# Transformer trunk with FFN, spatial-gating and compressed-attention layers in split precision

A Trainium2 kernel in Tile, and a series of changes to it. Each change is traced through the code, then its result is given.

The kernel runs four gated feed-forward layers, one spatial-gating layer and one three-branch attention layer on a 512-token, 1024-wide activation. The `Stream` class brings weight units in by DMA on the sync queue, and in the products with these units each operand is split into a rounded `hi` and a remainder `lo`, so one product is three matmuls into a PSUM bank. In `nsa`, a loop over 32 blocks emits `score` for block i and `value` for block i - `LAG`, with query projections mixed in as filler. Intermediates share 24 slabs of 512 columns, and PSUM is divided into tags A, B, C and D with 4, 2, 1 and 1 banks. The framework derives the semaphores from reads and writes of tiles, and a tile waits for its slot until an earlier tile of its tag has had its last reader.

## The inputs

The reference program's inputs, by name, type and shape:

~~~text
x: float32 [1, 512, 1024]
rel_table: float32 [32, 16]
ln_g: float32 [2, 3, 1024]
ln_b: float32 [2, 3, 1024]
ffn_w1: float32 [2, 2, 1024, 2816]
ffn_w3: float32 [2, 2, 1024, 2816]
ffn_w2: float32 [2, 2, 2816, 1024]
sgu_w_in: float32 [1, 1024, 4096]
sgu_ln_g: float32 [1, 2048]
sgu_ln_b: float32 [1, 2048]
sgu_w_s: float32 [1, 8, 128, 128]
sgu_b_s: float32 [1, 8, 128]
sgu_w_out: float32 [1, 2048, 1024]
kv_w: float32 [1024, 1536]
cmp_pe: float32 [2, 32, 64]
cmp_w1: float32 [2, 2048, 256]
cmp_b1: float32 [2, 256]
cmp_w2: float32 [2, 256, 64]
nsa_w_qg: float32 [1, 1024, 1072]
nsa_w_o: float32 [1, 1024, 1024]
~~~

## The kernel

This version passes the check below. Parts that the changes do not touch are left out, as marked.

~~~python
import itertools
import math
from contextlib import ExitStack
import concourse.bass as bass
import concourse.tile as tile
from concourse import mybir
from concourse.masks import make_identity
from concourse._compat import with_exitstack
F32 = mybir.dt.float32
F32R = mybir.dt.float32r
AF = mybir.ActivationFunctionType
ALU = mybir.AluOpType
PSUM = bass.MemoryType.PSUM
DRAM = bass.MemoryType.DRAM
P = 128
S = 512
D = 1024
NT = S // P
KD = D // P
FFN = 2816
NF = FFN // P
SGU_HALF = 2048
NSG = SGU_HALF // P
HEADS = 16
GROUPS = 4
HG = 4
DH = 64
NCMP = 31
PHI = 256
ALPHA = (2.0 * 2) ** 0.25
EPS = 1e-5
EPS_RES = EPS / (ALPHA * ALPHA)
NEG = -1e30
NREV = 640
NB = 5
NRAW = 3
NSUM = 4
NSLAB = 24
NPLAIN = 2
TAIL = 4
NLOC = 2
WARM = 9
LAG = 3
FILL0 = (3, 3, 3, 3, 2, 2, 0, 0)
FILL = (2, 2, 2, 2, 2, 2, 2, 2)
TAGS = ("AA", "AA", "BB", "CD")
TURN = "BBD"
NK = 1
NU = 4
@with_exitstack
def trunk_kernel(
    ctx: ExitStack,
    tc: tile.TileContext,
    x_tok: bass.AP,
    x_feat: bass.AP,
    wall: bass.AP,
    lnp: bass.AP,
    sgu_ln: bass.AP,
# ... lines 59 to 67 left out
):
    nc = tc.nc
    pool = lambda name, bufs, **kw: ctx.enter_context(tc.tile_pool(name=name, bufs=bufs, **kw))
    const = pool("const", 1)
    stream = pool("stream", NB)
    slabs = pool("slabs", 1)
    small = pool("small", 6)
    psum = pool("psum", 4, space=PSUM)
    dram = pool("dram", 1, space=DRAM)
    def bank(tag, name):
        return psum.tile([P, 512], F32, tag=tag, name=name, bufs={"A": 4, "B": 2, "C": 1, "D": 1}[tag])
    ident = const.tile([P, P], F32, name="ident")
    make_identity(nc, ident)
    half_neg = const.tile([P, 1], F32, name="half_neg")
    nc.vector.memset(half_neg, -0.5)
    x_sb = const.tile([P, NT, D], F32, name="x_sb")
    xhi = const.tile([P, 4, 4, 256], F32R, name="xhi")
    xlo = const.tile([P, 4, 4, 256], F32R, name="xlo")
    def slab(name):
        return slabs.tile([P, S], F32, tag="slab", name=name, bufs=NSLAB)
    def feat_rows(x, k, c0=0, c1=S):
        kb = k // 4
        if c1 - c0 == S:
            return x[:, kb::2, k % 4, :]
        j = c0 // 256
        return x[:, kb + 2 * j, k % 4, c0 - 256 * j:c1 - 256 * j]
    def split(hi, lo, src, sub=nc.vector):
        nc.scalar.activation(hi, src, AF.Copy)
        sub.tensor_tensor(lo, src, hi.bitcast(F32), op=ALU.subtract)
    class Stream:
        def __init__(self):
            self.unit = 0
            self.loads, self.jobs = [], []
            self.loaded, self.room, self.flip = 0, {0: NRAW, 1: NRAW, 2: NSUM}, 0
            self.cut = self.taken = self.freed = self.ring = 0
            self.raws, self.units, self.local, self.sums = {}, {}, {}, {}
            self.sums_pool, self.spare = None, []
        def loads_of(self, n, local=False, back=0):
            first = len(self.loads)
            at = self.unit - back
            for u in range(at, at + n):
                self.loads.append((u, 2 if local else self.flip))
                self.flip ^= not local
            self.unit = max(self.unit, at + n)
            return list(range(first, first + n))
        def plan(self, n):
            self.jobs += [("unit", i) for i in self.loads_of(n)]
        def plan_double(self):
            a, _, b, _ = self.loads_of(4)
            self.jobs += [("first", a), ("first", b), ("sum24", a), ("sum24", b), ("sum31", a), ("sum31", b),
                          ("last", a, b)]
        def plan_chunk(self):
            p11, p12 = self.loads_of(2), self.loads_of(2)
            p21, p22 = zip(*(self.loads_of(2, local=True) for _ in range(2)))
            again = [self.loads_of(1, back=3)[0], self.loads_of(1, back=1)[0]]
            each = lambda kind, of: [(kind, i) for i in of]
            self.jobs += each("keep", p11) + each("keep", p12)
            self.jobs += [("s2", *of) for of in zip(p11, p12, p21, p22)]
            self.jobs += each("unit", p22) + each("unit", p21) + each("unit", p12) + each("unit", again)
        def load(self, n=None):
            while self.loaded < (n or len(self.loads)):
                i = self.loaded
                u, kind = self.loads[i]
                if not self.room[kind] or (kind == 2 and self.sums_pool is None):
                    return
                self.room[kind] -= 1
                if kind == 2:
                    raw = self.sums_pool.tile([P, 1024], F32, tag="sum", name=f"raw{i}", bufs=NSUM)
                else:
                    raw = stream.tile([P, 1024], F32, tag=f"raw{kind}", name=f"raw{i}", bufs=NRAW)
                self.raws[i] = raw
                self.loaded += 1
                if i >= 2:
                    nc.sync.dma_start(raw, wall[u])
        def retire(self, i):
            del self.raws[i]
            self.room[self.loads[i][1]] += 1
        def mark(self, first, n, pool):
            for i in range(first, first + n):
                assert i >= self.cut
                self.local[i] = pool, n
        def prepare(self, i, hi, lo):
            kind, *of = self.jobs[i]
            u = of[0]
# ... lines 152 to 181 left out
        def new_sums(self):
            return [self.sums_pool.tile([P, 1024], F32, tag="sum", name=f"sum{n}", bufs=NSUM) for n in (31, 24)]
        def pump(self, n=NB):
            while self.cut < len(self.jobs) and (self.cut in self.local or self.ring < n):
                i = self.cut
                self.load()
                if i in self.local:
                    src, bufs = self.local[i]
                else:
                    src, bufs = stream, NB
                    self.ring += 1
                hi = src.tile([P, 1024], F32R, tag="whi", name=f"whi{i}", bufs=bufs)
                lo = src.tile([P, 1024], F32R, tag="wlo", name=f"wlo{i}", bufs=bufs)
                self.prepare(i, hi, lo)
                self.units[i] = (hi, lo)
                self.cut += 1
                self.load()
        def take(self):
            i = self.taken
            self.taken += 1
            return self.units.pop(i)
        def free(self, n=1):
            for _ in range(n):
                if self.freed not in self.local:
                    self.ring -= 1
                self.freed += 1
            self.pump()
    ws = Stream()
    def three(ps, pairs, first, last):
        n = len(pairs)
        for i, ((ah, al), (bh, bl)) in enumerate(pairs):
            nc.tensor.matmul(ps, ah, bh, start=first and i == 0, stop=False)
            nc.tensor.matmul(ps, ah, bl, start=False, stop=False)
            nc.tensor.matmul(ps, al, bh, start=False, stop=last and i == n - 1)
    def feat(ps, w, c0=0, c1=S):
        hi = w[0].rearrange("p (k m) -> p k m", k=KD)
        lo = w[1].rearrange("p (k m) -> p k m", k=KD)
        out = ps[:, c0:c1]
        if c1 - c0 == S:
            out = out.rearrange("p (j n) -> p j n", j=2)
        three(out, [((hi[:, k, :], lo[:, k, :]), (feat_rows(xhi, k, c0, c1), feat_rows(xlo, k, c0, c1)))
                    for k in range(KD)], True, True)
    def halves(name):
        units = [ws.take() for _ in range(4)]
        pss = [bank("A", name) for _ in range(4)]
        for c0 in (0, 256):
            for w, ps in zip(units, pss):
                feat(ps, w, c0, c0 + 256)
                if c0:
                    ws.free()
        return pss
    def tokmajor(ps, units, t):
        c0, c1 = t * P, (t + 1) * P
        for u, (hi, lo) in enumerate(units):
            h2 = hi.rearrange("p (k m) -> p k m", k=2)
            l2 = lo.rearrange("p (k m) -> p k m", k=2)
            three(ps, [((feat_rows(xhi, 2 * u + k, c0, c1), feat_rows(xlo, 2 * u + k, c0, c1)),
                        (h2[:, k, :], l2[:, k, :])) for k in range(2)], u == 0, u == 3)
    def rstd_of(var, eps):
        ve = small.tile([P, 1], F32, tag="ve", name="ve")
        nc.vector.tensor_scalar(ve, var, eps, None, op0=ALU.add)
        rs = small.tile([P, 1], F32, tag="rs", name="rs")
        nc.gpsimd.tensor_tensor(rs, ve, half_neg, op=ALU.pow)
        return rs
    def load_ln(src):
        gb = []
        for i in range(4):
            t = slab(f"gb{i}")
            nc.sync.dma_start(t, bass.AP(tensor=src.tensor, offset=src.offset + i * 512, ap=[[0, P], [1, 512]]))
            gb.append(t)
        return gb
    kept = {}
    def ln_tile(t, acc, c, gb, last, keep):
        st = small.tile([P, 2, 6], F32, tag="st", name="st")
# ... lines 256 to 260 left out
        mv = small.tile([P, 2], F32, tag="mv", name="mv")
# ... lines 262 to 274 left out
        for h in range(2):
# ... lines 276 to 282 left out
            if keep:
                x = slab(f"xf{t}{h}")
                nc.scalar.activation(x, pt, AF.Copy)
                kept[b, t % 2] = x.rearrange("p (k m) -> p k m", k=4)
    def down(n, rows, c, src, own=None, last=False, keep=False):
        acc = [[bank(TAGS[t][h], f"acc{t}{h}") for h in range(2)] for t in range(NT)]
        def step(t, j, a, w, halves=(0, 1)):
            s, e = j == 0, j == n - 1
            ahi, alo = a(t)
            for i, (st, mv) in enumerate(((ahi, w[0]), (ahi, w[1]), (alo, w[0]))):
                for h in halves:
                    nc.tensor.matmul(acc[t][h], st, mv[:, h * 512:(h + 1) * 512], start=s and i == 0,
                                     stop=e and i == 2)
# ... lines 296 to 317 left out
    def early_row(tile):
        hi, lo = (slab("s0").bitcast(F32R) for _ in range(2))
        split(hi, lo, tile)
        return hi, lo
    def split_rows(pool, tiles, first):
        def rows(j):
            if j == 0:
                hi, lo = first
            else:
                hi = pool.tile([P, S], F32R, tag="shi", name="shi", bufs=TAIL + 2)
                lo = pool.tile([P, S], F32R, tag="slo", name="slo", bufs=TAIL + 2)
                split(hi, lo, tiles[j])
            return lambda t: (hi[:, t * P:(t + 1) * P], lo[:, t * P:(t + 1) * P])
        return rows
    def plan_ffn():
        ws.plan(2 * NPLAIN)
        for _ in range((NF - NPLAIN) // 2):
            ws.plan_double()
        ws.plan(NF)
    def plan_sgu():
        ws.plan(4)
        ws.plan_chunk()
        ws.plan_chunk()
        ws.plan(2)
        ws.plan_double()
        ws.plan_double()
        ws.plan(2 + NSG)
    def combos(x, fp, own=False):
        new = lambda n: [fp.tile([P, 4, 256], F32R, tag=f"x{n}{h}", name=f"x{n}{h}", bufs=1) for h in ("hi", "lo")]
# ... lines 347 to 374 left out
        def product(ps, w, b, start):
            for k in range(4):
                for i, (st, mv) in enumerate(((0, 0), (0, 1), (1, 0))):
                    nc.tensor.matmul(ps, w[st][:, k, :], b[mv][:, k, :], start=start and k == 0 and i == 0,
                                     stop=k == 3 and i == 2, skip_group_check=True)
# ... lines 380 to 407 left out
    def blocks_of(t1, t2, t3):
        blk = lambda b: (xhi[:, b], xlo[:, b])
        return dict(b11=blk(0), b21=blk(1), b22=blk(3), t1=t1, t2=t2, t3=t3, t4=blk(2))
    def ffn(idx, last=False, first=False, keep=False):
        hts = []
        def gate(f, pa, pb):
            h = slab(f"h{f}")
            nc.scalar.activation(h, pa, AF.Silu)
            nc.vector.tensor_tensor(h, h, pb, op=ALU.mult)
            hts.append(h)
        with tc.tile_pool(name=f"up{idx}", bufs=2, reuse_waits="tile") as fp:
            ws.sums_pool = fp
            ws.spare.append(ws.new_sums())
            if not first:
                pss = halves("pab")
                x32 = lambda b, e: kept.pop((b, e))
                t1, t2, t3, t4 = combos(x32, fp)
                gate(0, pss[0], pss[1])
                gate(1, pss[2], pss[3])
            else:
                for f in range(2):
                    ps2 = []
                    for _ in range(2):
                        ps = bank("A", "pab")
                        feat(ps, ws.take())
                        ws.free()
                        ps2.append(ps)
                    gate(f, *ps2)
                x32 = lambda b, e: xf[:, 4 * (b % 2):4 * (b % 2) + 4, 256 * (b // 2) + e * P:256 * (b // 2) + e * P + P]
                t1, t2, t3, t4 = combos(x32, fp)
            for f in t4:
                f()
            x = blocks_of(t1, t2, t3)
            def gated(_):
                tmp = fp.tile([P, 768], F32, tag="tmp", name="tmp", bufs=4)
                h = slab(f"h{len(hts)}")
                hts.append(h)
                def first_half(ps):
                    nc.scalar.activation(h[:, :256], ps, AF.Silu, scale=-1.0)
                    nc.vector.tensor_tensor(h, h, tmp[:, :512], op=ALU.mult)
                return (tmp[:, :512], tmp[:, 512:],
                        lambda: nc.scalar.activation(h[:, 256:], tmp[:, 512:], AF.Silu, scale=-1.0), first_half)
            while len(hts) < NF:
                double(x, gated)
                if first and len(hts) == 4:
                    for t in range(NT):
                        nc.sync.dma_start(x_sb[:, t, :], x_tok[t])
            ws.sums_pool = None
        with tc.tile_pool(name=f"dn{idx}", bufs=2, reuse_waits="tile") as fp:
            down(NF, split_rows(fp, hts, early_row(hts[0])), 0.5 / ALPHA, lnp[idx], fp, last, keep)
    def sgu(idx):
        us = [None] * NSG
        with tc.tile_pool(name="sgu", bufs=2, reuse_waits="tile") as sp:
# ... lines 461 to 465 left out
            wst = sp.tile([P, 8, P], F32, tag="wst", name="wst", bufs=1)
# ... lines 467 to 470 left out
            bst = sp.tile([P, 8, P], F32, tag="bst", name="bst", bufs=1)
            nc.sync.dma_start(bst, bass.AP(tensor=b_s.tensor, offset=b_s.offset, ap=[[0, P], [1, 8 * P]]))
            gb = sp.tile([P, 2, NSG], F32, tag="gb", name="gbf", bufs=1)
# ... lines 474 to 476 left out
            stats = sp.tile([P, NT, 4, 6], F32, tag="stats", name="stats", bufs=1)
# ... lines 478 to 489 left out
            def new(c, t):
                v[c][t] = slab(f"v{c}{t}")
                return v[c][t]
            def done(c, t, src, scale=1.0):
                nc.scalar.activation(v[c][t], src, AF.Gelu, scale=scale)
                nc.vector.bn_stats(stats[:, t, c, :], v[c][t])
            def plus(c, t, ps):
                nc.vector.tensor_tensor(v[c][t], v[c][t], ps, op=ALU.add)
# ... lines 498 to 526 left out
            ones = small.tile([P, P], F32, tag="ones", name="ones", bufs=1)
# ... lines 528 to 534 left out
            for t in range(NT):
                mv = small.tile([P, 2], F32, tag="mvv", name="mvv", bufs=NT)
                nc.vector.bn_aggr(mv, stats[:, t, :, :])
                rs = rstd_of(mv[:, 1:2], EPS)
                nb = small.tile([P, 1], F32, tag="nb", name="nb", bufs=NT)
                nc.vector.scalar_tensor_tensor(nb, mv[:, 0:1], -1.0, rs, op0=ALU.mult, op1=ALU.mult)
                mvs.append((rs, nb))
            def normal(c):
                for t in range(NT):
                    nc.scalar.activation(v[c][t], v[c][t], AF.Identity, scale=mvs[t][0], bias=mvs[t][1])
            def mixed(j, m):
# ... lines 546 to 550 left out
                b = sp.tile([P, P], F32, tag="b", name="b")
# ... lines 552 to 557 left out
            def mix(j):
                m = mixed(j, sp.tile([P, S], F32, tag="m", name="m", bufs=1))
                nc.vector.tensor_tensor(us[j], us[j], m, op=ALU.mult)
            def plain(j):
                ps = bank("A", "pu")
                feat(ps, ws.take())
                ws.free()
                us[j] = slab(f"u{j}")
                nc.scalar.activation(us[j], ps, AF.Gelu)
            def pair(j):
                def out(s):
                    a, b = us[j + 2 * s], us[j + 2 * s + 1] = slab(f"u{j + 2 * s}"), slab(f"u{j + 2 * s + 1}")
                    def first_half(ps):
                        nc.scalar.activation(b[:, :256], ps, AF.Gelu, scale=-1.0)
                        nc.scalar.activation(a, a, AF.Gelu)
                    return a, b[:, 256:], lambda: nc.scalar.activation(b[:, 256:], b[:, 256:], AF.Gelu,
                                                                       scale=-1.0), first_half
                double(x, out)
# ... lines 576 to 595 left out
        with tc.tile_pool(name="dnsgu", bufs=2, reuse_waits="tile") as sp:
            down(NSG, split_rows(sp, us, first), 1.0 / ALPHA, lnp[idx], sp, keep=True)
    v_dr = dram.tile([P, NT, 1024], F32, name="v_dr")
    k_dr = dram.tile([2, 2, 2, P, S], F32, name="k_dr")
    rev_dr = dram.tile([HEADS, NREV], F32, name="rev_dr")
    skew_dr = [dram.tile([P, NREV], F32, name=f"skew_dr{h}") for h in range(HEADS)]
    kc, vc = [], []
    def rel_bias(kp):
        rl = small.tile([32, HEADS], F32, tag="rl", name="rl", bufs=1)
        nc.sync.dma_start(rl, rel)
        oh = kp.tile([P, D], F32, tag="cw", name="oh", bufs=4)
# ... lines 607 to 609 left out
        rv = kp.tile([P, D], F32, tag="cw", name="rv", bufs=4)
# ... lines 611 to 617 left out
    def shared_kv():
        kvc = pool("kvc", 1)
        kc.extend(kvc.tile([P, GROUPS, 32], F32R, name=f"kc{i}") for i in range(2))
        vc.append(kvc.tile([P, GROUPS, 2, DH], F32R, name="vc"))
        with tc.tile_pool(name="kv", bufs=2, reuse_waits="tile") as kp:
            pe = kp.tile([P, 2, 2, 16], F32, tag="pe", name="pe", bufs=1)
            nc.sync.dma_start(pe, cmp_pe)
            b1 = kp.tile([P, 2, 2], F32, tag="b1", name="b1", bufs=1)
            nc.sync.dma_start(b1, cmp_b1)
            w2 = kp.tile([P, 2, 2, P], F32, tag="w2", name="w2", bufs=1)
# ... lines 628 to 630 left out
            for t in range(NT):
                ps = bank("A", "pv")
                tokmajor(ps, us, t)
                vv = kp.tile([P, 8, 2, DH], F32R, tag="vv", name="vv")
# ... lines 635 to 639 left out
            for kv in range(2):
                fl = kp.tile([P, 16, GROUPS, NCMP], F32, tag="fl", name="fl")
                fls.append(fl)
                for gp in range(2):
# ... lines 644 to 646 left out
                    for e in range(2):
                        r = slice(e * DH, e * DH + DH)
                        for par in range(2):
                            src = ps[r, :].rearrange("p (n j b) -> p b j n", j=8, b=2)[:, par]
                            o = slice(par * DH, par * DH + DH)
                            for jh in range(2):
                                nc.vector.tensor_tensor(
                                    fl[o, 8 * jh:8 * jh + 8, 2 * gp + e, :], src[:, :, jh:jh + NCMP],
                                    pe[r, kv, par, 8 * jh:8 * jh + 8].unsqueeze(2).to_broadcast([DH, 8, NCMP]),
                                    op=ALU.add)
            for br in range(2):
                for gp in range(2):
# ... lines 659 to 661 left out
                    hi = kp.tile([P, 512], F32R, tag="hi", name="khi")
                    lo = kp.tile([P, 512], F32R, tag="lo", name="klo")
                    split(hi, lo, ps)
                    nc.sync.dma_start(k_dr[br, gp, 0], hi.bitcast(F32))
                    nc.sync.dma_start(k_dr[br, gp, 1], lo.bitcast(F32))
            NC4 = GROUPS * NCMP
            for kv in range(2):
                flat = fls[kv].rearrange("p j g n -> p j (g n)")
                pss = [bank("B", "ph"), bank("B", "ph")]
                for q in range(4):
                    cw = kp.tile([P, D], F32, tag="cw", name="cw", bufs=4)
                    nc.sync.dma_start(cw, cmp_w1[kv, q])
                    cv = cw.rearrange("p (j m) -> p j m", j=4)
                    for j in range(4):
                        for m in range(2):
                            nc.tensor.matmul(pss[m][:, :NC4], cv[:, j, m * P:(m + 1) * P], flat[:, 4 * q + j, :],
                                             start=q == 0 and j == 0, stop=q == 3 and j == 3)
                hid = []
                for m in range(2):
                    hd = kp.tile([P, NC4], F32, tag="hd", name="hd", bufs=4)
                    nc.scalar.activation(hd, pss[m][:, :NC4], AF.Gelu, bias=b1[:, kv, m:m + 1])
                    hid.append(hd)
                ps = bank("C", "pc2")
                if kv == 0:
                    for m in range(2):
                        nc.tensor.matmul(ps[:, :NC4], w2[:, 0, m, :], hid[m], start=m == 0, stop=m == 1)
                    pv = ps[:, :NC4].rearrange("p (g n) -> p g n", g=GROUPS)
                    for d, c in ((slice(0, NCMP), slice(0, NCMP)), (slice(NCMP, 32), slice(NCMP - 1, NCMP))):
                        split(kc[0][:, :, d], kc[1][:, :, d], pv[:, :, c])
                else:
                    for g in range(GROUPS):
                        for m in range(2):
                            nc.tensor.matmul(ps[:NCMP, g * DH:(g + 1) * DH], hid[m][:, g * NCMP:(g + 1) * NCMP],
                                             w2[:, 1, m, 0:DH], start=m == 0, stop=m == 1)
                    split(vc[0][:NCMP, :, 0, :], vc[0][:NCMP, :, 1, :],
                          ps[:NCMP, :GROUPS * DH].rearrange("p (g d) -> p g d", g=GROUPS))
    def nsa(idx):
        with tc.tile_pool(name="nsa", bufs=2, reuse_waits="tile") as ap:
            qs = [None] * HEADS
            def queries(j, ps):
                for e in range(2):
                    r, o = slice(e * DH, e * DH + DH), slice(DH - e * DH, P - e * DH)
                    q = ap.tile([P, S], F32R, tag="qs", name=f"qs{2 * j + e}", bufs=8)
                    nc.scalar.activation(q[r, :], ps[r, :], AF.Copy, scale=DH ** -0.5)
                    nc.vector.scalar_tensor_tensor(q[o, :], ps[r, :], DH ** -0.5, q[r, :].bitcast(F32),
                                                   op0=ALU.mult, op1=ALU.subtract)
                    qs[2 * j + e] = q
            us = [ws.take() for _ in range(3)]
            pss = [bank("A", "pq") for _ in range(3)]
            for c0 in (0, 256):
                for u, ps in zip(us, pss):
                    feat(ps, u, c0, c0 + 256)
            ws.free(3)
            gt = slab("gt")
            nc.scalar.activation(gt, pss[0], AF.Copy)
            pg = bank("B", "pgt")
            for t in range(NT):
                nc.tensor.transpose(pg[:, t * P:(t + 1) * P], gt[:, t * P:(t + 1) * P], ident)
            gates = ap.tile([P, 3, HEADS, NT], F32, tag="gates", name="gates", bufs=1)
            nc.scalar.activation(gates.rearrange("p b h t -> p t h b"),
                                 pg.rearrange("p (t c) -> p t c", t=NT)[:, :, :3 * HEADS]
                                 .rearrange("p t (h b) -> p t h b", b=3), AF.Exp, scale=-1.0)
            nc.vector.tensor_scalar(gates, gates, 1.0, 1.0e37, op0=ALU.add, op1=ALU.min)
            nc.vector.reciprocal(gates, gates)
            nc.gpsimd.affine_select(gates[:, 0, :, 0], gates[:, 0, :, 0], pattern=[[0, HEADS]],
                                    compare_op=ALU.is_ge, fill=0.0, base=-31, channel_multiplier=1)
            queries(0, pss[1])
            queries(1, pss[2])
            env = {}
            def load_group(g):
                gp, r0 = g // 2, (g % 2) * DH
                ks, vt, ub = [], [], []
                for hh in range(HG):
                    u = slab("u")
                    sk = skew_dr[g * HG + hh][:, :]
                    nc.sync.dma_start(u, bass.AP(tensor=sk.tensor, offset=sk.offset + P - 1,
                                                 ap=[[NREV - 1, P], [1, S]]))
                    ub.append(u)
                for br in range(2):
                    kk = []
                    for hl in range(2):
                        k = ap.tile([P, 32 * (1 - br) + S], F32R, tag=f"k{br}{hl}", name=f"k{br}{hl}", bufs=NK)
                        if br == 0:
                            nc.gpsimd.tensor_copy(k[:, :32], kc[hl][:, g, :].bitcast(F32))
                        for half in range(2):
                            nc.sync.dma_start(k[half * DH:half * DH + DH, 32 * (1 - br):].bitcast(F32),
                                              k_dr[br, gp, hl, r0:r0 + DH, :])
                        kk.append(k)
                    ks.append(kk)
                    v = ap.tile([P, NT, P], F32R, tag=f"v{br}", name=f"v{br}", bufs=2)
                    c0 = (br * GROUPS + g) * P
                    nc.sync.dma_start(v.bitcast(F32), v_dr[:, :, c0:c0 + P])
                    vt.append(v)
                env[g] = ks, vt, ub
            def stats():
                return (small.tile([P, HG], F32, tag="mn", name="mn"), small.tile([P, HG], F32, tag="sm", name="sm"))
            def inverse(sm):
                rc = small.tile([P, HG], F32, tag="rc", name="rc")
                nc.vector.reciprocal(rc, sm)
                return rc
            def score(g, qt, br, store):
                ks, vt, ub = env[g]
                qc = slice(qt * P, (qt + 1) * P)
                nk, ni = (qt + 1) * P, 8 * qt + 7
                j0 = 384 - P * qt + 31
                cmp = br == 1
                joint = cmp and 32 + nk <= S
                c0 = 32 if cmp else 0
                mn, sm = stats()
                pr = []
                if cmp:
                    mnc, smc = stats()
                    pc = ap.tile([P, HG, 32], F32, tag="pc", name="pc", bufs=3)
                    if not joint:
                        psc = bank("A", "psc")
                def head(hh):
                    q = qs[g * HG + hh]
                    ps = bank("A", "pss")
                    for i in range(2):
                        k = ks[br - 1][i]
                        if joint:
                            nc.tensor.matmul(ps[:, :32 + nk], q[:, qc], k[:, :32 + nk], start=i == 0, stop=i == 1)
                        else:
                            nc.tensor.matmul(ps[:, :nk], q[:, qc], k[:, c0:c0 + nk], start=i == 0, stop=i == 1)
                            if cmp:
                                nc.tensor.matmul(psc[:, hh * 32:hh * 32 + 32], q[:, qc], k[:, :32],
                                                 start=i == 0, stop=i == 1)
                    p = slab("p")
                    m0 = 32 if joint else 0
                    nc.vector.tensor_tensor_reduce(
                        out=p[:, :nk], in0=ps[:, m0:m0 + nk], in1=ub[hh][:, S - nk:S], op0=ALU.add, op1=ALU.min,
                        scale=-1.0, scalar=3.0e38, accum_out=mn[:, hh:hh + 1])
                    nc.scalar.activation(p[:, :nk], p[:, :nk], AF.Exp, bias=mn[:, hh:hh + 1], scale=-1.0,
                                         accum_out=sm[:, hh:hh + 1])
                    pr.append(p)
                    if cmp:
                        src = ps[:, :ni] if joint else psc[:, hh * 32:hh * 32 + ni]
                        nc.vector.tensor_tensor_reduce(
                            out=pc[:, hh, :ni], in0=src, in1=ub[hh][:, j0:j0 + 16 * (ni - 1) + 1:16], op0=ALU.add,
                            op1=ALU.min, scale=-1.0, scalar=3.0e38, accum_out=mnc[:, hh:hh + 1])
                    if hh < HG - 1:
                        return
                    rc = inverse(sm)
                    for i in range(HG):
                        h = g * HG + i
                        nc.gpsimd.tensor_scalar(pr[i][:, :nk], pr[i][:, :nk], rc[:, i:i + 1],
                                                gates[:, br, h, qt:qt + 1], op0=ALU.mult, op1=ALU.mult)
                    if cmp:
                        nc.gpsimd.tensor_tensor(pc[:, :, :ni], pc[:, :, :ni],
                                                mnc.unsqueeze(2).to_broadcast([P, HG, ni]), op=ALU.subtract)
                        nc.scalar.activation(pc[:, :, :ni], pc[:, :, :ni], AF.Exp, scale=-1.0)
                        nc.vector.tensor_reduce(smc, pc[:, :, :ni], axis=mybir.AxisListType.X, op=ALU.add)
                        rc = inverse(smc)
                        sc = small.tile([P, HG], F32, tag="sc", name="sc")
                        nc.gpsimd.tensor_tensor(sc, rc, gates[:, 0, g * HG:(g + 1) * HG, qt], op=ALU.mult)
                        nc.gpsimd.tensor_tensor(pc[:, :, :ni], pc[:, :, :ni],
                                                sc.unsqueeze(2).to_broadcast([P, HG, ni]), op=ALU.mult)
                    store[g, qt, br] = pr, pc if cmp else None
                return [lambda hh=hh: head(hh) for hh in range(HG)]
            po_of = {}
            turns = itertools.cycle(TURN)
            outs = []
            def o_rows(x, g, qt):
                b, k, c = g // 2 + 2 * (qt // 2), 2 * (g % 2), (qt % 2) * P
                return x[:, b, k:k + 2, c:c + P]
            def flush(g, qt):
                po = po_of.pop((g, qt))
                qc = slice(qt * P, (qt + 1) * P)
                ol = slab("ol")[:DH, :]
                nc.scalar.activation(ol, po[DH:P, :], AF.Copy)
                o = ap.tile([P, 2, P], F32, tag="o", name="o", bufs=13)
                view = lambda a: a.rearrange("p (j e q) -> p j e q", j=2, e=2)
                for e in range(2):
                    nc.vector.tensor_tensor(o[e * DH:e * DH + DH], view(po[0:DH, :])[:, :, e, :],
                                            view(ol)[:, :, e, :], op=ALU.add)
                outs.append((g, qt, o))
                if g == GROUPS - 1:
                    for g_, qc_, o_ in outs:
                        split(o_rows(xhi, g_, qc_), o_rows(xlo, g_, qc_), o_, nc.gpsimd)
                    outs.clear()
            def value(g, qt, br, store):
                if br == 1:
                    po_of[g, qt] = bank("C", "po")
                po = po_of[g, qt]
                pr, pc = store.pop((g, qt, br))
                ni = 8 * qt + 7
                pts = {}
                def turn(kb):
                    n = ni if kb < 0 else P
                    pt = bank(next(turns), "pt")
                    for hh in range(HG):
                        src = pc[:, hh, :n] if kb < 0 else pr[hh][:, kb * P:(kb + 1) * P]
                        nc.tensor.transpose(pt[:n, hh * P:(hh + 1) * P], src, ident)
                    th = ap.tile([P, S], F32R, tag="th", name="th")
                    tl = ap.tile([P, S], F32R, tag="tl", name="tl")
                    split(th[:n, :], tl[:n, :], pt[:n, :])
                    pts[kb] = th[:n, :], tl[:n, :]
                def add(kb):
                    first, last = br == 1 and kb < 0, br == 2 and kb == qt
                    th, tl = pts.pop(kb)
                    v = vc[0][:ni, g].rearrange("p h d -> p (h d)") if kb < 0 else env[g][1][br - 1][:, kb, :]
                    nc.tensor.matmul(po, v, th, start=first, stop=False)
                    nc.tensor.matmul(po, v, tl, start=False, stop=last)
                    if last:
                        flush(g, qt)
                lo = -1 if br == 1 else 0
                steps = [lambda: turn(lo)]
                steps += [lambda kb=kb: (turn(kb), add(kb - 1)) for kb in range(lo + 1, qt + 1)]
                steps.append(lambda: add(qt))
                return steps
            def fill(j):
                hold = {}
                def step(k):
                    if k == 0:
                        hold["ps"], hold["w"] = bank("A", "pq"), ws.take()
                    hi, lo = (w.rearrange("p (k m) -> p k m", k=KD) for w in hold["w"])
                    three(hold["ps"].rearrange("p (j n) -> p j n", j=2),
                          [((hi[:, k, :], lo[:, k, :]), (feat_rows(xhi, k), feat_rows(xlo, k)))],
                          k == 0, k == KD - 1)
                    if k == KD - 1:
                        ws.free()
                        queries(j, hold["ps"])
                return [lambda k=k: step(k) for k in range(KD)]
            def merge(*lists):
                order = sorted(((i + 0.5) / len(l), li, i) for li, l in enumerate(lists) for i in range(len(l)))
                for _, li, i in order:
                    lists[li][i]()
            blocks = [(g, qt, br) for g in range(GROUPS) for qt in range(NT) for br in (1, 2)]
            store = {}
            filler = {}
            for g in range(GROUPS - 1):
                steps = fill(2 * g + 2) + fill(2 * g + 3)
                at = 0
                for i in range(8):
                    n = (FILL0 if g == 0 else FILL)[i]
                    filler[8 * g + i] = steps[at:at + n]
                    at += n
            load_group(0)
            for i in range(len(blocks) + LAG):
                lists = []
                if i < len(blocks):
                    lists.append(score(*blocks[i], store))
                if i >= LAG:
                    lists.append(value(*blocks[i - LAG], store))
                if filler.get(i):
                    lists.append(filler[i])
                merge(*lists)
                if i % 8 == 3 and i // 8 < GROUPS - 1:
                    load_group(i // 8 + 1)
            rows = lambda j: lambda t: tuple(feat_rows(x, j, t * P, (t + 1) * P) for x in (xhi, xlo))
            down(KD, rows, 1.0 / ALPHA, lnp[idx], keep=True)
    xf = x_sb.rearrange("p t (e c) -> p (t e) c", e=2)
    zero = slab("zero").bitcast(mybir.dt.bfloat16)[:, :S]
    nc.vector.memset(zero, 0.0)
    idle = bank("D", "idle")
    for _ in range(WARM):
        nc.tensor.matmul(idle, zero[:, :P], zero, start=True, stop=True)
    plan_ffn()
    plan_sgu()
    plan_ffn()
    ws.plan(12)
    plan_ffn()
    ws.plan(9 + KD)
    plan_ffn()
    assert ws.unit == wall.shape[0]
    ws.load(3)
    def first_unit(i, h):
        sl = slice(h * 512, (h + 1) * 512)
        nc.sync.dma_start(ws.raws[i][:, sl], wall[i][:, sl])
    def first_x(k):
        nc.sync.dma_start(xf[:, k, :], x_feat[k])
    first_unit(0, 0)
    first_x(0)
    first_x(1)
    first_unit(1, 0)
    first_x(2)
    first_x(3)
    first_unit(0, 1)
    first_x(4)
    first_unit(1, 1)
    for k in range(5, KD):
        first_x(k)
    ws.pump(1)
    def split_x(k):
        split(feat_rows(xhi, k), feat_rows(xlo, k), xf[:, k, :].rearrange("p (j n) -> p j n", j=2))
    for k in range(2):
        split_x(k)
    ws.pump(2)
    for k in range(2, KD):
        split_x(k)
    ws.pump()
    ffn(0, first=True, keep=True)
    sgu(1)
    ffn(2, keep=True)
    shared_kv()
    ffn(3)
    nsa(4)
    ffn(5, last=True)
def _buckets():
    import numpy as np
    n = np.arange(S - 1, -1, -1)
    nf = np.maximum(n, 1).astype(np.float32)
    large = 16 + (np.log(nf / np.float32(16)) / np.float32(math.log(128 / 16)) * np.float32(16)).astype(np.int32)
    b = np.where(n < 16, n, np.minimum(large, 31))
    oh = np.zeros((32, S), np.float32)
    oh[b, np.arange(S)] = 1.0
    return oh
def _layout(i):
    import numpy as np
    def cols(w):
        n = w.shape[1] // P
        return w.reshape(KD, P, n, P).transpose(2, 1, 0, 3).reshape(n, P, 1024)
    def chunks(w):
        n = w.shape[1] // 512
        return w.reshape(4, 2, P, n, 512).transpose(3, 0, 2, 1, 4).reshape(4 * n, P, 1024)
    def rows(w):
        return w.reshape(-1, P, 1024)
    def ffn(l, j):
        a, b = cols(i["ffn_w1"][l, j]), cols(i["ffn_w3"][l, j])
        swapped = a.reshape(NF, P, 2, 512)[:, :, ::-1].reshape(NF, P, 1024)
        up = np.concatenate([np.stack([a, b], 1)[:NPLAIN], np.stack([b, swapped], 1)[NPLAIN:]])
        return [up.reshape(-1, P, 1024), rows(i["ffn_w2"][l, j])]
    kv = i["kv_w"].reshape(D, 6, 256)
    qg = i["nsa_w_qg"][0]
    gate = np.concatenate([qg[:, D:], np.zeros((D, P - 3 * HEADS), np.float32)], 1)
    w_in = i["sgu_w_in"][0]
    units = []
    units += ffn(0, 0)
    u, v = cols(w_in[:, :SGU_HALF]), chunks(w_in[:, SGU_HALF:]).reshape(2, 2, 2, 2, P, 1024)
    units += [u[:4]]
    for c in v:
        units += [c[0].reshape(4, P, 1024), c[1].swapaxes(0, 1).reshape(4, P, 1024)]
    units += [u[4:6]]
    for k in range(6, NSG - 2, 2):
        units += [u[k:k + 1], u[k + 1:k + 2].reshape(P, 2, 512)[:, ::-1].reshape(1, P, 1024)]
    units += [u[NSG - 2:]]
    units += [rows(i["sgu_w_out"][0])]
    units += ffn(0, 1)
    units += [chunks(np.concatenate([kv[:, 3], kv[:, 5]], 1))]
    units += [cols(kv[:, s]) for s in (0, 1, 2, 4)]
    units += ffn(1, 0)
    units += [cols(gate), cols(qg[:, :D]), rows(i["nsa_w_o"][0])]
    units += ffn(1, 1)
    x = i["x"][0]
    return dict(
        x_tok=x.reshape(NT, P, D),
        x_feat=x.T.reshape(KD, P, S),
        wall=np.concatenate(units, 0),
        lnp=np.stack([i["ln_g"].reshape(6, D), i["ln_b"].reshape(6, D)], 1),
        sgu_ln=np.stack([i["sgu_ln_g"].reshape(NSG, P), i["sgu_ln_b"].reshape(NSG, P)]).transpose(2, 0, 1),
        w_s=i["sgu_w_s"][0].transpose(2, 0, 1),
        b_s=i["sgu_b_s"][0],
        rel=i["rel_table"],
        onehot=_buckets(),
        cmp_w1=i["cmp_w1"].reshape(2, 4, 4, P, PHI).transpose(0, 1, 3, 2, 4).reshape(2, 4, P, 1024),
        cmp_w2=np.concatenate([i["cmp_w2"]] * 2, 2).reshape(2, 2, P, P).transpose(0, 2, 1, 3),
        cmp_pe=np.concatenate([i["cmp_pe"].reshape(2, 16, 2, DH).transpose(3, 0, 2, 1)] * 2, 0),
        cmp_b1=i["cmp_b1"].reshape(2, 2, P).transpose(2, 0, 1),
    )
def kernel(**inputs):
# ... lines 1022 to 1026 left out
    for name, a in _layout({k: np.asarray(v) for k, v in inputs.items()}).items():
        a = np.ascontiguousarray(a)
        arrays[f"in_{name}_dram"] = a
        args.append(nc.dram_tensor(f"in_{name}_dram", a.shape, mybir.dt.from_np(a.dtype), kind="ExternalInput").ap())
    args.append(nc.dram_tensor("out_0_dram", (NT, P, D), F32, kind="ExternalOutput").ap())
# ... lines 1032 to 1036 left out
~~~

## The check

Each version is built for the chip and then run in the instruction-level simulator with its race detector on. The run must end, and the outputs must be finite and agree with the reference within bounds. A version can fail by a data race (a PSUM bank conflict among them), a semaphore race, a deadlock, NaN or inf, wrong values, a read of memory that it has not written, or a refusal by the build. The simulator fills memory that was never written with NaN and refuses most reads of bytes that still belong to an earlier tile. Tile gives a tile its slot at its first write; tiles of one tag take their slots in the order in which the code first writes them, while other ready work may be reordered; a deadlock over slots is found when the kernel is built.

## Change 1, to the kernel above

~~~diff
--- before.py
+++ after.py
@@ -678,8 +678,18 @@
                                              start=q == 0 and j == 0, stop=q == 3 and j == 3)
                 hid = []
                 for m in range(2):
-                    hd = kp.tile([P, NC4], F32, tag="hd", name="hd", bufs=4)
-                    nc.scalar.activation(hd, pss[m][:, :NC4], AF.Gelu, bias=b1[:, kv, m:m + 1])
+                    bias = b1[:, kv, m:m + 1]
+                    if kv == 0:
+                        hd = kp.tile([P, NC4], F32, tag="hd", name="hd")
+                        nc.scalar.activation(hd, pss[m][:, :NC4], AF.Gelu, bias=bias)
+                    else:
+                        hd = slab("hd").rearrange("p (g h n) -> p g h n", g=GROUPS, h=HG)
+                        nc.gpsimd.memset(hd, 0.0)
+                        src = pss[m][:, :NC4].rearrange("p (g n) -> p g n", g=GROUPS)
+                        for g in range(GROUPS):
+                            nc.scalar.activation(hd[:, g, :, :NCMP],
+                                                 src[:, g, :].unsqueeze(1).to_broadcast([P, HG, NCMP]), AF.Gelu,
+                                                 bias=bias)
                     hid.append(hd)
                 ps = bank("C", "pc2")
                 if kv == 0:
@@ -691,10 +701,10 @@
                 else:
                     for g in range(GROUPS):
                         for m in range(2):
-                            nc.tensor.matmul(ps[:NCMP, g * DH:(g + 1) * DH], hid[m][:, g * NCMP:(g + 1) * NCMP],
+                            nc.tensor.matmul(ps[:, g * DH:(g + 1) * DH], hid[m][:, g].rearrange("p h n -> p (h n)"),
                                              w2[:, 1, m, 0:DH], start=m == 0, stop=m == 1)
-                    split(vc[0][:NCMP, :, 0, :], vc[0][:NCMP, :, 1, :],
-                          ps[:NCMP, :GROUPS * DH].rearrange("p (g d) -> p g d", g=GROUPS))
+                    split(vc[0][:, :, 0, :], vc[0][:, :, 1, :],
+                          ps[:, :GROUPS * DH].rearrange("p (g d) -> p g d", g=GROUPS))
     def nsa(idx):
         with tc.tile_pool(name="nsa", bufs=2, reuse_waits="tile") as ap:
             qs = [None] * HEADS
@@ -772,6 +782,7 @@
                 if cmp:
                     mnc, smc = stats()
                     pc = ap.tile([P, HG, 32], F32, tag="pc", name="pc", bufs=3)
+                    nc.gpsimd.memset(pc, 0.0)
                     if not joint:
                         psc = bank("A", "psc")
                 def head(hh):
~~~

The change lays the `kv == 1` hidden activations out in slabs as zero-padded groups of 32 columns repeated per head, fills `vc` on all 128 partitions, and zeroes each `pc` tile before use. Two things are to be checked: whether every column of `hd` that the matmuls into `ps` read is written, and whether the `slab`, `hd` and `pc` slots suffice in first-write order.

A slab is `[P, S]`, 512 columns, which the rearrange reads as 4 groups of 4 heads of 32. `nc.gpsimd.memset(hd, 0.0)` writes all 512, and each group's Gelu then writes `hd[:, g, :, :NCMP]`, 31 of every 32. The operand `hid[m][:, g]` takes 128 columns: 124 activations and four zeros, all written. Each group finishes `m` 0 and 1 before the next begins. By the Trainium skill's PSUM page a later `start` clears written-bits, not data, so all 128 rows by 256 columns of `ps` stand when `split` fills `vc`.

The `hd` tag serves two tiles, both from `kv == 0`, in the pool's two buffers. The `kv == 1` pair takes two slabs beside the eight `xf` slabs that `ffn(2, keep=True)` leaves for `ffn(3)`, 10 of 24 on the printed lines. A `pc` tile, first written by its memset in even step i, is read by `turn(-1)` in step i + 3. The one of step i - 4 was read in step i - 1, so two of three slots are held.

Verdict: it passes the check.

Result: the version passed the check.

## Change 2, to the kernel above

~~~diff
--- before.py
+++ after.py
@@ -732,7 +732,7 @@
                 gp, r0 = g // 2, (g % 2) * DH
                 ks, vt, ub = [], [], []
                 for hh in range(HG):
-                    u = slab("u")
+                    u = ap.tile([P, S], F32, tag=f"u{hh}", name=f"u{hh}", bufs=1) if hh < 2 else slab("u")
                     sk = skew_dr[g * HG + hh][:, :]
                     nc.sync.dma_start(u, bass.AP(tensor=sk.tensor, offset=sk.offset + P - 1,
                                                  ap=[[NREV - 1, P], [1, S]]))
@@ -748,7 +748,7 @@
                                               k_dr[br, gp, hl, r0:r0 + DH, :])
                         kk.append(k)
                     ks.append(kk)
-                    v = ap.tile([P, NT, P], F32R, tag=f"v{br}", name=f"v{br}", bufs=2)
+                    v = ap.tile([P, NT, P], F32R, tag=f"v{br}", name=f"v{br}", bufs=1)
                     c0 = (br * GROUPS + g) * P
                     nc.sync.dma_start(v.bitcast(F32), v_dr[:, :, c0:c0 + P])
                     vt.append(v)
@@ -924,31 +924,21 @@
     ws.plan(9 + KD)
     plan_ffn()
     assert ws.unit == wall.shape[0]
-    ws.load(3)
-    def first_unit(i, h):
-        sl = slice(h * 512, (h + 1) * 512)
-        nc.sync.dma_start(ws.raws[i][:, sl], wall[i][:, sl])
-    def first_x(k):
-        nc.sync.dma_start(xf[:, k, :], x_feat[k])
-    first_unit(0, 0)
-    first_x(0)
-    first_x(1)
-    first_unit(1, 0)
-    first_x(2)
-    first_x(3)
-    first_unit(0, 1)
-    first_x(4)
-    first_unit(1, 1)
-    for k in range(5, KD):
-        first_x(k)
-    ws.pump(1)
+    ws.load(4)
     def split_x(k):
-        split(feat_rows(xhi, k), feat_rows(xlo, k), xf[:, k, :].rearrange("p (j n) -> p j n", j=2))
-    for k in range(2):
-        split_x(k)
-    ws.pump(2)
-    for k in range(2, KD):
-        split_x(k)
+        hi, lo, src = feat_rows(xhi, k), feat_rows(xlo, k), xf[:, k, :].rearrange("p (j n) -> p j n", j=2)
+        if k:
+            split(hi, lo, src)
+        else:
+            nc.vector.tensor_copy(hi, src)
+            nc.vector.tensor_tensor(lo, src, hi.bitcast(F32), op=ALU.subtract)
+    for k in range(KD):
+        sl = slice(k % 2 * 512, k % 2 * 512 + 512)
+        if k == 0:
+            nc.scalar.dma_start(xf[:, k, :], x_feat[k])
+        nc.sync.dma_start(ws.raws[k // 2][:, sl], wall[k // 2][:, sl])
+        if k:
+            nc.sync.dma_start(xf[:, k, :], x_feat[k])
     ws.pump()
     ffn(0, first=True, keep=True)
     sgu(1)
@@ -979,8 +969,11 @@
     def ffn(l, j):
         a, b = cols(i["ffn_w1"][l, j]), cols(i["ffn_w3"][l, j])
         swapped = a.reshape(NF, P, 2, 512)[:, :, ::-1].reshape(NF, P, 1024)
-        up = np.concatenate([np.stack([a, b], 1)[:NPLAIN], np.stack([b, swapped], 1)[NPLAIN:]])
-        return [up.reshape(-1, P, 1024), rows(i["ffn_w2"][l, j])]
+        up = np.concatenate([np.stack([a, b], 1)[:NPLAIN], np.stack([b, swapped], 1)[NPLAIN:]]).reshape(-1, P, 1024)
+        if l == j == 0:
+            f = up[:2 * NPLAIN].reshape(4, P, KD, P).transpose(2, 1, 0, 3)
+            up[:4] = f.reshape(4, 2, P, 512).transpose(0, 2, 1, 3).reshape(4, P, 1024)
+        return [up, rows(i["ffn_w2"][l, j])]
     kv = i["kv_w"].reshape(D, 6, 256)
     qg = i["nsa_w_qg"][0]
     gate = np.concatenate([qg[:, D:], np.zeros((D, P - 3 * HEADS), np.float32)], 1)
~~~

The change gives two `u` tiles their own tags, cuts `v` to one buffer, and rewrites the opening loads, `split_x` and the layout of the first four `wall` units. Two things are to be checked: whether `xhi` and `xlo` are written before `feat` reads them in `ffn(0, first=True)`, and whether the order `_layout` gives those units is the order `feat` assumes.

Ahead of `ffn(0, first=True, keep=True)`, the printed writer of `xhi` and `xlo` is `split_x`, through `split` or, at `k` 0, through `nc.vector.tensor_copy(hi, src)`. The old code called it in two loops, `for k in range(2):` and `for k in range(2, KD):`. The diff deletes both and keeps the `def`. The new `for k in range(KD):` holds only DMA starts into `xf` and `ws.raws[k // 2]`, so `split_x` runs zero times.

`ffn` then calls `feat(ps, ws.take())` before it reaches `combos`. The first matmul of `three` takes `feat_rows(xhi, 0, 0, 512)` as its moving operand, and nothing has written any of the eight slices of `xhi`. The kernel reads memory it never wrote.

`_layout` holds a second fault. Unit i of the first four now carries slices 2i and 2i + 1 of four weights, while `feat` still reads a unit as `k=KD`, eight slices of one weight. That would give wrong values, but values are compared after the run, and the unwritten read stops its first `feat`.

Verdict: it reads memory that it has not written, or goes out of bounds.

Result: the version read memory that it had not written, or went out of bounds.

~~~text
RuntimeError: Attempt to read data for sbuf tensor xhi_80 (id: 9) accessed memory that's uninitialized
~~~

## Change 3, on top of change 1

~~~diff
--- before.py
+++ after.py
@@ -858,21 +858,30 @@
                 ni = 8 * qt + 7
                 pts = {}
                 def turn(kb):
-                    n = ni if kb < 0 else P
                     pt = bank(next(turns), "pt")
-                    for hh in range(HG):
-                        src = pc[:, hh, :n] if kb < 0 else pr[hh][:, kb * P:(kb + 1) * P]
-                        nc.tensor.transpose(pt[:n, hh * P:(hh + 1) * P], src, ident)
                     th = ap.tile([P, S], F32R, tag="th", name="th")
                     tl = ap.tile([P, S], F32R, tag="tl", name="tl")
-                    split(th[:n, :], tl[:n, :], pt[:n, :])
-                    pts[kb] = th[:n, :], tl[:n, :]
+                    if kb < 0:
+                        nc.tensor.transpose(pt[:, :P], pc.rearrange("p h n -> p (h n)"), ident)
+                        th, tl, pt = th[:, :P], tl[:, :P], pt[:, :P]
+                    else:
+                        for hh in range(HG):
+                            nc.tensor.transpose(pt[:, hh * P:(hh + 1) * P], pr[hh][:, kb * P:(kb + 1) * P], ident)
+                    split(th, tl, pt)
+                    pts[kb] = th, tl
                 def add(kb):
-                    first, last = br == 1 and kb < 0, br == 2 and kb == qt
+                    last = br == 2 and kb == qt
                     th, tl = pts.pop(kb)
-                    v = vc[0][:ni, g].rearrange("p h d -> p (h d)") if kb < 0 else env[g][1][br - 1][:, kb, :]
-                    nc.tensor.matmul(po, v, th, start=first, stop=False)
-                    nc.tensor.matmul(po, v, tl, start=False, stop=last)
+                    if kb < 0:
+                        for hh in range(HG):
+                            r = slice(32 * hh, 32 * hh + ni)
+                            v, o = vc[0][r, g].rearrange("p h d -> p (h d)"), po[:, hh * P:(hh + 1) * P]
+                            nc.tensor.matmul(o, v, th[r, :], start=True, stop=False, skip_group_check=True)
+                            nc.tensor.matmul(o, v, tl[r, :], start=False, stop=False, skip_group_check=True)
+                        return
+                    v = env[g][1][br - 1][:, kb, :]
+                    nc.tensor.matmul(po, v, th, start=False, stop=False, skip_group_check=True)
+                    nc.tensor.matmul(po, v, tl, start=False, stop=last, skip_group_check=True)
                     if last:
                         flush(g, qt)
                 lo = -1 if br == 1 else 0
~~~

The change transposes `pc` for all four heads at once and replaces the compressed-branch matmuls with one pair per head, each on its own 32-row slice and `po` columns. Two things are to be checked: whether rows `r` of `vc[0]`, `th` and `tl` belong to head `hh`, and whether every head's columns of `po` still accumulate when the later `start=False` matmuls arrive.

`pc.rearrange("p h n -> p (h n)")` puts head `hh`, entry n, at column 32·hh + n, so the transpose leaves it on that row of `pt`, and `split` carries the rows into `th` and `tl`. The version it starts from repeats the compressed values in `vc` once per head at the same pitch. With `ni` at most 31, `r` names the right head's rows.

`po` is one 2 KiB bank, and each head writes 128 of its columns on all 128 partitions. The operands start at partitions 0, 32, 64 and 96 with 7 rows at `qt` 0, which makes four 32-row tiles of the array. The Trainium skill's TensorE page has such tiles run concurrently; its PSUM page forbids different row tiles one bank at the same time and leaves the ordering to software. Between head 0's `tl` matmul and head 1's `th` matmul the loop puts no wait, so their writes to `po` race.

Each `start=True` also clears the whole bank's written-bits, so later `start=False` matmuls would overwrite heads 0 to 2. Head 1's first matmul comes sooner.

Verdict: it fails with a data race.

Result: the version failed with a data race.

~~~text
PsumBankConflict: PSUM bank conflict (core 0): PE WRITE(po_14402) and the earlier PE WRITE(po_14402) both use PSUM bank 7, partitions 0-31, and nothing orders them: the earlier instruction is PE instruction #9244 and engine PE is only synchronized with PE instructions through #9225. PSUM collision: two Tensor Engine matmuls from different row tiles (stationary operands at SBUF partitions 0 and 32, tiling mode 32x128) write the same PSUM bank quadrant (partitions 0-127 and 0-127) without ordering. The PE array runs different row tiles of one tiling mode concurrently; on trn2 this is NRT error 1004 (PSUM_COLLISION) at 4 or more fp32 columns per matmul and silently wrong sums at 1-2 columns. Order the two with a semaphore wait, or put them on different banks. (neuron-cc's scheduler fences such pairs, in a pass concourse does not run; Tile serializes the accesses to each PSUM bank.)
[cut]
~~~

## Change 4, to the kernel above

~~~diff
--- before.py
+++ after.py
@@ -732,7 +732,7 @@
                 gp, r0 = g // 2, (g % 2) * DH
                 ks, vt, ub = [], [], []
                 for hh in range(HG):
-                    u = slab("u")
+                    u = ap.tile([P, S], F32, tag=f"u{hh}", name=f"u{hh}", bufs=1) if hh < 2 else slab("u")
                     sk = skew_dr[g * HG + hh][:, :]
                     nc.sync.dma_start(u, bass.AP(tensor=sk.tensor, offset=sk.offset + P - 1,
                                                  ap=[[NREV - 1, P], [1, S]]))
@@ -748,7 +748,7 @@
                                               k_dr[br, gp, hl, r0:r0 + DH, :])
                         kk.append(k)
                     ks.append(kk)
-                    v = ap.tile([P, NT, P], F32R, tag=f"v{br}", name=f"v{br}", bufs=2)
+                    v = ap.tile([P, NT, P], F32R, tag=f"v{br}", name=f"v{br}", bufs=1)
                     c0 = (br * GROUPS + g) * P
                     nc.sync.dma_start(v.bitcast(F32), v_dr[:, :, c0:c0 + P])
                     vt.append(v)
~~~

The change moves the first two `u` tiles of each group from the slabs to single-buffered tags in `ap`, and cuts the `v` tags from two buffers to one. Two things are to be checked: whether `v0` and `v1` can be reloaded after the previous group's last `add` without a cycle of waits, and whether `u0` and `u1` are released before the next group's `score` needs them.

`load_group(g + 1)` is called after step 8g + 3, while group g's `v0` and `v1` are still in use. At `LAG` 3 the last reader of `v0` is block 8g + 6 in step 8g + 9, and of `v1` block 8g + 7 in step 8g + 10. The new DMAs wait for those `add` calls, which need `env[g]`, `th`, `tl` and `po` and nothing from group g + 1's `v0` and `v1`. The new tiles are first read in steps 8g + 11 and 8g + 12, so those waits run one way. In `load_group` the DMAs of `k10` and `k11` stand after `v0`'s on the sync queue, and `score` reads them in step 8g + 9, but their slots are free after step 8g + 7, and ready work may be scheduled ahead of the waiting `v0` DMA.

`u0` and `u1` are last read by `head(0)` and `head(1)` in step 8g + 7, and their successors first in step 8g + 8. Steps 8g + 4 to 8g + 7 take no `env` entry but `env[g]`, and the filler's weight loads may likewise be scheduled ahead, so the release does not depend on the waiting DMAs.

Slabs now hold at most 12 + 3 `p`, four `u` and one `ol`, 20 of 24. In `ap`, `v0` and `v1` give back 2 × 2048 bytes per partition and `u0` and `u1` take 2 × 2048, so the pool keeps its size.

Verdict: it passes the check.

Result: the version passed the check.

## Change 5, to the kernel above

~~~diff
--- before.py
+++ after.py
@@ -39,8 +39,9 @@
 NPLAIN = 2
 TAIL = 4
 NLOC = 2
-WARM = 9
-LAG = 3
+WARM = 10
+LAG = 4
+ORDER = ((0, 1, 3, 2), (0, 1, 3, 2), (0, 1, 3, 2), (0, 1, 2, 3))
 FILL0 = (3, 3, 3, 3, 2, 2, 0, 0)
 FILL = (2, 2, 2, 2, 2, 2, 2, 2)
 TAGS = ("AA", "AA", "BB", "CD")
@@ -80,6 +81,7 @@
     make_identity(nc, ident)
     half_neg = const.tile([P, 1], F32, name="half_neg")
     nc.vector.memset(half_neg, -0.5)
+    const.tile([P, 8], F32, name="pad")
     x_sb = const.tile([P, NT, D], F32, name="x_sb")
     xhi = const.tile([P, 4, 4, 256], F32R, name="xhi")
     xlo = const.tile([P, 4, 4, 256], F32R, name="xlo")
~~~

The change raises `LAG` to 4 and `WARM` to 10, and adds an `ORDER` constant and a `pad` tile in `const`. Two things are to be checked: whether the 24 `slab` slots serve the `u`, `p` and `ol` tiles in first-write order at the longer lag, and whether the slots of `pc`, `v0` and `v1` are released before later tiles need them.

A block's four `p` slabs are released by `turn(qt)` of its `value`, four steps after its `score`. After step 8g + 3 the code holds 16 `p` and the `u` of two groups, 24 slabs. The next `p` waits for `turn(0)` of block 8g, which stands later in the code but needs only finished `pr` tiles, `ident` and a `pt` bank of tag B or D. It depends on no new slab, so it is scheduled first and frees four. Steps 8g + 5 to 8g + 7 go the same way; where `flush` takes an `ol` before `head(3)`, its vector readers follow at once and hand that slot to the last `p`. Group g's `u` go after step 8g + 7, and the peak drops to 16 + 3 + 4.

`pc` of steps i, i - 2 and i - 4 fill three of three slots; that of i - 6 was read in step i - 2. Group g's `v0` and `v1` are last read by step 8g + 11, just before `load_group(g + 2)`. Nothing uses `ORDER` or `pad`, and the tenth warm-up matmul writes `idle`, which is never read.

Verdict: it passes the check.

Result: the version passed the check.
